# A change to a kernel

A Trainium2 kernel in raw Bass. Each change is traced through the code before it is run; then its result is given, and at the end why.

## The inputs

From the reference program:

~~~python
D_MODEL = 2048
BATCH = 1
SEQ = 256
DEPTH = 1
CHUNK = 64
Q_BLOCK = 128
HEAD_DIM = 128
D_MIX = D_MODEL
D_SB = D_MIX // 2
D_CH = D_MIX - D_SB
N_HEADS_SB = D_SB // HEAD_DIM
N_HEADS_CH = D_CH // HEAD_DIM
LEFT_CHUNKS = 8
BAND = LEFT_CHUNKS + 1
REL_CLIP = 256
N_REL = REL_CLIP + CHUNK
D_IN = 4 * D_SB + 4 * D_CH
NORM_EPS = 1e-6
NEG_BIG = -1e30
MLA_NOPE = 128
MLA_ROPE = 64
MLA_V = 128
MLA_HEADS = D_MODEL // MLA_V
MLA_Q_RANK = 768
MLA_KV_RANK = 512
MLA_QK = MLA_NOPE + MLA_ROPE
ROPE_THETA = 10000.0
SWA_HEAD_DIM = 64
SWA_HEADS = D_MODEL // SWA_HEAD_DIM
SWA_KV_HEADS = 4
SWA_GROUP = SWA_HEADS // SWA_KV_HEADS
WINDOW = 128
BLOCK = 128
REL_BUCKETS = 32
REL_MAX_DIST = 128
D_FF = 5632
CONV_WIDTH = 3
EPS = 1e-6
NEG = -1e30
MLA_IN = MLA_Q_RANK + MLA_KV_RANK + MLA_ROPE
SWA_Q = SWA_HEADS * SWA_HEAD_DIM
SWA_KV = SWA_KV_HEADS * SWA_HEAD_DIM
N_BRANCH = 2
IN_COLS = MLA_IN + SWA_Q + 2 * SWA_KV + N_BRANCH * D_MODEL
_drawn_inputs = setup_inputs
def setup_inputs(seed=0):
    out = dict(first_inputs(seed))
    for name, value in second_inputs(seed + 1).items():
        if name != "x":
            out[name + "_2"] = value
    return out
def setup_inputs(seed=0):
    import zlib
    import numpy as np
    out = dict(_drawn_inputs(seed))
    spreads = {}
    factors = {'norm_g': 6.122,
     'q_norm_g': 8.0,
     'k_norm_g': 8.0,
     'rel_bias': 8.0,
     'g_q_lat_2': 50.392,
     'g_kv_lat_2': 23.096,
     'sinks_2': 56.128,
     'conv_b_2': 200.0,
     'c_2': 3.509,
     'w_ada_2': 3.298,
     'b_ada_2': 8.0,
     'g_pre_mix_2': 8.0,
     'g_post_mix_2': 8.0,
     'w_in_2': 4.818,
     'w_uq_2': 5.144,
     'w_ukv_2': 4.839,
     'rel_bias_2': 44.38,
     'w_o_2': 4.82,
     'g_pre_ffn_2': 8.0,
     'g_post_ffn_2': 8.0,
     'w_up_2': 4.689,
     'conv_w_2': 4.679,
     'w_down_2': 4.686}
    for name, (base, spread) in spreads.items():
        noise = np.random.default_rng([zlib.crc32(name.encode()), seed]).standard_normal(out[name].shape)
        drawn = base * np.exp(spread * noise) if base else spread * noise
        out[name] = __import__('jax').numpy.asarray(drawn.astype(out[name].dtype))
    for name, factor in factors.items():
        out[name] = (out[name] * factor).astype(out[name].dtype)
    return out
~~~

## The kernel

This version passes the check below. Parts that the changes do not touch are left out, as marked.

~~~python
from contextlib import ExitStack, contextmanager
import numpy as np
import concourse.bass as bass
from concourse import mybir
F32 = mybir.dt.float32
F32R = mybir.dt.float32r
BF16 = mybir.dt.bfloat16
ALU = mybir.AluOpType
ACT = mybir.ActivationFunctionType
AX = mybir.AxisListType
ds = bass.ds
P = 128
SEQ = 256
ST = SEQ // P
D = 2048
KT = D // P
PANEL = 512
SLOTS = KT // 2
AHEAD = 3
RING = 4
# ... lines 21 to 27 left out
MLA_H, ROPE, Q_RANK, KV_RANK = 16, 64, 768, 512
# ... lines 29 to 40 left out
class Tally:
# ... lines 42 to 47 left out
        if self.i is not None and key in self.stride:
# ... lines 49 to 52 left out
    def ready(self, sem, k=1):
        return self._next(("ready", sem.name), k) + self.credits.get(sem.name, 0)
    def free(self, sem, k=1):
        return self._next(("free", sem.name), k)
    def skip(self, sem, k=1, what="ready"):
        self._next((what, sem.name), k)
    @contextmanager
    def loop(self, n, **strides):
        keys = {}
        for name, k in strides.items():
            what, sem = name.split("_", 1)
            keys[(what, sem)] = k
        before = dict(self.count)
# ... lines 66 to 74 left out
def block_kernel(nc, x, norm_g, w_in, q_norm_g, k_norm_g, rel_bias, w_out, c_2, w_ada_2, b_ada_2,
# ... lines 76 to 79 left out
    with ctx:
# ... lines 81 to 89 left out
        def sem(name):
            s = ctx.enter_context(nc.semaphore(name))
            semaphores[name] = s
            return s
# ... lines 94 to 96 left out
        aT = sb("aT", [P, KT, 2, SEQ], F32R)
# ... lines 98 to 145 left out
        ones = sb("ones", [P, P])
# ... lines 147 to 160 left out
        smx = sb("smx", [P, 28])
        sink = sb("sink", [P, SWA_H])
        minus_sink = sb("minus_sink", [P, ST, SWA_H])
        PS = ctx.enter_context(nc.psum_tensor("PS", [P, 8, 512], F32))
# ... lines 165 to 172 stand in the diff
        expanded = pT[0:SWA_H, 1, 0:383]
        conv_g = [s_sb[:, 0, 0:SEQ], pT[:, 0, 0:SEQ]]
        conv_u = [s_sb[:, 1, 0:SEQ], pT[:, 1, 0:SEQ]]
        halves = [[bias[:, 2 * SEQ * b + SEQ * k:2 * SEQ * b + SEQ * (k + 1)] for k in range(2)] for b in range(2)]
# ... lines 177 to 183 left out
        landed = [sem(f"landed{i}") for i in range(RING)]
        hi_ready, lo_ready = sem("hi_ready"), sem("lo_ready")
        chunk_used = sem("chunk_used")
        acc_ready = sem("acc_ready")
        acc_free = [sem("acc_free0"), sem("acc_free1")]
# ... lines 189 to 203 left out
        silu_ready = sem("silu_ready")
        act_step, dve_step, pool_step = sem("act_step"), sem("dve_step"), sem("pool_step")
        var_ready, std_ready = sem("var_ready"), sem("std_ready")
        x2_ready = sem("x2_ready")
# ... lines 208 to 214 stand in the diff
        o_ready, o_done = sem("o_ready"), sem("o_done")
        sums_b_ready, mean_b_ready, inv_b_ready = sem("sums_b_ready"), sem("mean_b_ready"), sem("inv_b_ready")
        sb_staged, sb_transposed, sb_qkT = sem("sb_staged"), sem("sb_transposed"), sem("sb_qkT")
        sb_zdone, sb_ln, sb_spdone, sb_cum = sem("sb_zdone"), sem("sb_ln"), sem("sb_spdone"), sem("sb_cum")
# ... lines 219 to 229 left out
        conv_b, conv_sum = sem("conv_b"), sem("conv_sum")
# ... lines 231 to 254 left out
        SKEW = 4
        UNITS = tuple((j, (s,)) for s in range(ST) for j in range(SKEW)) + \
            tuple((j, tuple(range(ST))) for j in range(SKEW, SLOTS))
        GROUPS = tuple((j, tuple(range(ST))) for j in range(SLOTS))
# ... lines 259 to 266 left out
        def due(slot, after, start, before):
            j, odd = divmod(slot - after, 2)
# ... lines 269 to 279 left out
        N_PANELS = 16 + 4 + 3 + 1 + 4 + 4 + 4 + 4
        UQ, N_UQ, N_UKV = 4 * (HD + ROPE), 4 * QT, 4 * VT
        @block.sync
        def _(sp):
            T = Tally(sp, credits)
            n_raw, n_ada, n_bias = [0], [0], [0]
            def load(src, first=False):
                m = n_raw[0]
                n_raw[0] += 1
                if not first:
                    sp.wait_ge(lo_ready, T.ready(lo_ready))
# ... lines 291 to 296 left out
                sp.dma_start(dst, src).then_inc(landed[m % RING], 16)
            def load_chunk(w, j, c0, first=False, width=PANEL):
                load(w[2 * P * j:2 * P * (j + 1), ds(c0, width)].rearrange("(k p) n -> p k n", p=P), first)
            def load_ada(row, c0):
                j = n_ada[0] % 2
                n_ada[0] += 1
                sp.wait_ge(ada_done, T.free(ada_done))
# ... lines 304 to 335 left out
            def chunk_bias(h):
                b = n_bias[0] % 2
                n_bias[0] += 1
                sp.wait_ge(bias_used, T.free(bias_used))
# ... lines 340 to 437 left out
        def _(pool):
# ... lines 439 to 472 left out
            def stage_sb(h):
                pool.wait_ge(sb_transposed, T.free(sb_transposed))
# ... lines 475 to 477 left out
            pool.wait_ge(acc_free[1], credits["acc_free1"] + 9)
# ... lines 479 to 482 left out
            pool.wait_ge(rows_T, 8 + SLOTS // 2)
# ... lines 484 to 508 left out
            pool.wait_ge(rows_ready, 4)
# ... lines 510 to 512 left out
            pool.wait_ge(acc_free[1], credits["acc_free1"] + 16 + 4 + 3)
# ... lines 514 to 523 left out
            def stage_mla(pair):
                pool.wait_ge(qk_transposed, T.free(qk_transposed))
# ... lines 526 to 533 left out
            def stage_swa(group, j):
                pool.wait_ge(qk_transposed, T.free(qk_transposed))
# ... lines 536 to 541 left out
            pool.wait_ge(acc_free[1], credits["acc_free1"] + 16 + 4 + 4 + 1)
            def window_bias(pair):
                b = pair % 2
                pool.wait_ge(bias_used, T.free(bias_used))
# ... lines 546 to 549 left out
            T.skip(bias_used, N_B, "free")
# ... lines 551 to 564 left out
            nc.gpsimd.dma_start(B_MIX, bass.AP(b_ada_2.tensor, GT1 * D, [[0, P], [1, D]])).then_inc(row_landed, 16)
            for s in range(ST):
                nc.gpsimd.dma_start(X[:, s, :], x1_dram[s * P:(s + 1) * P, :]).then_inc(x_again, 16)
            pool.wait_ge(rows_T, T_SEAM_4)
# ... lines 569 to 575 stand in the diff
            T = Tally(act, credits)
            n = [0]
            def split(width=PANEL):
                m = n[0]
                n[0] += 1
                act.wait_ge(landed[m % RING], T.ready(landed[m % RING], 16))
                act.wait_ge(chunk_used, T.free(chunk_used))
                nc.scalar.activation(part_of(w_hi, m, width), part_of(raw, m, width), ACT.Copy).then_inc(hi_ready, 1)
# ... lines 584 to 587 left out
            def square(src, total, scratch=None):
                width = src.shape[-1]
                dst = s_sb[:, :, :].rearrange("p a b -> p (a b)")[:, 0:width] if scratch is None else scratch[:, 0:width]
# ... lines 591 to 598 left out
            def columns_hi(j, dst, gain=None, shift=None, banks=B_T):
                act.wait_ge(rows_T, T.ready(rows_T))
                bank = PS[:, banks + j % 4, :]
                if gain is None:
                    last = nc.scalar.activation(dst[:, 2 * j:2 * j + 2, :], bank.rearrange("p (k t) -> p k t", k=2),
                                                ACT.Copy)
                else:
                    for k in range(2):
# ... lines 607 to 613 stand in the diff
                    act.wait_ge(aT_ready, before + u - 1)
                own = P * tiles[0]
                w = P * len(tiles)
                for k in range(2):
# ... lines 618 to 623 stand in the diff
                    if out is not None and slot == SLOTS - 1:
                        out()
                    split()
                    if slot <= SKEW:
                        scaled_unit(len(units) - SKEW + slot - 1, units, *seam)
            def after_T(kind, j=0):
                act.wait_ge(qk_transposed, T.ready(qk_transposed))
                act.wait_ge(scores_done, T.free(scores_done))
                if kind == "mla":
                    T.skip(scores_done, 1, "free")
# ... lines 634 to 642 left out
            def after_S(kind, i=None, j=None):
                act.wait_ge(nm_full, T.ready(nm_full))
                act.wait_ge(p_transposed, T.free(p_transposed))
                n = 2 if kind == "swa" else 1
                def by_tile(at):
# ... lines 648 to 657 left out
            def after_P(kind):
                act.wait_ge(p_transposed, T.ready(p_transposed))
                act.wait_ge(o_ready, T.free(o_ready))
# ... lines 661 to 663 left out
            def squares_b(p):
                for s in range(ST):
                    act.wait_ge(acc_free[s], T.ready(acc_free[s]))
# ... lines 667 to 670 left out
            def sb_T():
                act.wait_ge(sb_transposed, T.ready(sb_transposed))
                act.wait_ge(sb_zdone, T.free(sb_zdone))
                nc.scalar.activation(qkT[:, 0:SEQ], PS[:, B_T, 0:SEQ], ACT.Copy, scale=float(HD ** -0.5))
                nc.scalar.activation(qkT[:, SEQ:], PS[:, B_T, SEQ:], ACT.Copy).then_inc(sb_qkT, 1)
            def sb_Z(b):
                act.wait_ge(sb_zdone, T.ready(sb_zdone))
                act.wait_ge(sb_cum, T.free(sb_cum))
# ... lines 679 to 687 left out
            def sb_C(b):
                act.wait_ge(sb_cum, T.ready(sb_cum))
                act.wait_ge(sb_o_ready, T.free(sb_o_ready))
                nc.scalar.activation(pT[:, 0, 0:SEQ], PS[:, B_Z[b][0], 0:SEQ], ACT.Exp)
                nc.scalar.activation(pT[:, 1, 0:P], PS[:, B_Z[b][1], 0:P], ACT.Exp).then_inc(sb_w_done, 1)
            def products(s, chunks=SLOTS):
                if s == 0:
                    act.wait_ge(acc_ready, T.ready(acc_ready))
                else:
                    act.wait_ge(chunk_used, T.ready(chunk_used, chunks))
            def inv_x(s):
                return stat[:, 8 + s:9 + s]
            def copy_out(dst, chunks=SLOTS, row_scale=None):
                for s in range(ST):
                    products(s, chunks)
                    d = dst(s)
                    nc.scalar.activation(d, PS[:, s, 0:d.shape[-1]], ACT.Copy,
                                         scale=row_scale(s) if row_scale else 1.0).then_inc(acc_free[s], 1)
# ... lines 706 to 708 left out
            def gate(func, gates=GATES[1], row_scale=None):
                act.wait_ge(gates_used, T.free(gates_used))
                for s in range(ST):
                    products(s)
                    nc.scalar.activation(gates[:, s, :], PS[:, s, :], func,
                                         scale=row_scale(s) if row_scale else 1.0).then_inc(acc_free[s], 1)
# ... lines 715 to 827 left out
            def x1_squares(p):
                for s in range(ST):
                    act.wait_ge(acc_free[s], T.ready(acc_free[s]))
# ... lines 831 to 839 left out
            def last_x1_square(s):
                act.wait_ge(acc_free[s], T.ready(acc_free[s]))
# ... lines 842 to 866 left out
            for slot in range(SLOTS):
                if slot == SLOTS - 1:
                    for s in range(ST):
                        products(s)
                        nc.scalar.activation(KR[:, s, :], PS[:, s, LAT - 2 * PANEL - ROPE:LAT - 2 * PANEL], ACT.Copy)
                        nc.scalar.activation(LATR[:, s, 2 * PANEL:LAT], PS[:, s, 0:LAT - 2 * PANEL], ACT.Copy)\
                            .then_inc(acc_free[s], 1)
# ... lines 874 to 881 left out
            for e in range(2):
                part = slice(ROPE * e, ROPE * (e + 1))
# ... lines 884 to 886 left out
            for g in range(4):
                for k in range(QT):
                    if k == QT - 1:
# ... lines 890 to 893 left out
                        act.wait_ge(chunk_used, T.ready(chunk_used, QT))
# ... lines 895 to 897 left out
                    if g == 0 and k < 4:
                        part, s = divmod(k, ST)
                        act.wait_ge(acc_free[s], 1 + 16 + 4 + 3)
# ... lines 901 to 906 left out
            for g in range(4):
                for k in range(VT):
                    if k == VT - 1:
                        for s in range(ST):
                            if s == 0:
                                act.wait_ge(v_acc, g + 1)
                            else:
                                act.wait_ge(chunk_used, T.ready(chunk_used, VT))
# ... lines 915 to 938 left out
            def gained_squares(p, rows=range(ST)):
                for s in rows:
                    act.wait_ge(acc_free[s], 1 + N_PANELS - 4 + p + 1)
# ... lines 942 to 953 left out
            seam_4 = (GROUPS, T_SEAM_4, lambda k: gains[:, 1, k:k + 1], lambda k: mod[:, SH2, k:k + 1], B_UP1)
# ... lines 955 to 965 left out
            act.nop().then_inc(var_ready, 1)
            root(1, 1)
            gained_squares(3, [1])
            act.nop().then_inc(var_ready, 1)
# ... lines 970 to 976 stand in the diff
            scaled_unit(3, *seam_4)
            def cross(b, bank, parts=(0, 1)):
                if b == 0 and 1 in parts:
                    act.wait_ge(chunk_used, T.ready(chunk_used, SLOTS))
                for k in parts:
                    last = nc.scalar.activation(halves[b][k], PS[:, bank + 2 * k, SEQ:2 * SEQ], ACT.Copy)
                last.then_inc(conv_b, 1)
            def taps(pair, b, summed=None):
                act.wait_ge(conv_sum, summed or T.ready(conv_sum))
                act.wait_ge(y_done, T.free(y_done))
                for k, (dst, tile) in enumerate(((conv_g[b], pair), (conv_u[b], pair + FT))):
# ... lines 988 to 997 left out
            def up_panel(before, odd, last=False):
                for slot in range(SLOTS):
                    split()
                    if slot in (2, 3):
                        taps(before + slot - 2, slot - 2)
                    if slot < 2:
                        cross(slot, (0 if odd else B_UP1) + slot)
# ... lines 1005 to 1008 left out
                    if last and slot == 6:
                        act.wait_ge(spread_done, 3)
                        nc.scalar.activation(ADA_GT2, PS[:, 0:4, :].rearrange("p b n -> p (b n)"), ACT.Copy)\
                            .then_inc(g_copied, 1)
# ... lines 1013 to 1019 stand in the diff
                up_panel(i * 4 + 2, False)
            up_panel(40, True, last=True)
            for b in range(2):
                cross(b, B_UP1 + b, (1,))
            split()
            y_split(2, 0)
            for b in range(2):
                taps(42 + b, b, credits["conv_sum"] + FT + 2)
# ... lines 1028 to 1058 left out
        def _(dve):
            T = Tally(dve, credits)
            n = [0]
            def split(width=PANEL):
                m = n[0]
                n[0] += 1
                dve.wait_ge(hi_ready, T.ready(hi_ready))
                nc.vector.tensor_tensor(part_of(w_lo, m, width), part_of(raw, m, width),
                                        part_of(w_hi, m, width).bitcast(F32), ALU.subtract).then_inc(lo_ready, 1)
            def link(ins):
                ins.then_inc(dve_step, 1)
                dve.wait_ge(dve_step, T.ready(dve_step))
            give(dve, "acc_free0", "acc_free1", "ada_done", "s_read", "o_done", "bias_used", "conv_sum", "y_done", "gates_used",
                 "sb_o_done")
            def products(s, chunks=SLOTS):
                if s == 0:
                    dve.wait_ge(acc_ready, T.ready(acc_ready))
                else:
                    dve.wait_ge(chunk_used, T.ready(chunk_used, chunks))
            def gated(s, squares=False):
                if squares:
                    dve.wait_ge(gate_ready, T.ready(gate_ready))
                else:
                    dve.wait_ge(acc_free[s], T.ready(acc_free[s]))
# ... lines 1083 to 1086 left out
            def copy_out(dst, chunks=SLOTS):
                for s in range(ST):
                    products(s, chunks)
                    d = dst(s)
                    nc.vector.tensor_copy(d, PS[:, s, 0:d.shape[-1]]).then_inc(acc_free[s], 1)
            def scaled_out(dst):
                for s in range(ST):
                    products(s)
                    nc.vector.tensor_scalar(dst(s), PS[:, s, :], stat[:, 8 + s:9 + s], None, ALU.mult)\
                        .then_inc(acc_free[s], 1)
# ... lines 1097 to 1102 left out
            def ada(acc, half, kt):
# ... lines 1104 to 1106 left out
                part = acc[:, 1024 * half:1024 * (half + 1)]
                dve.wait_ge(ada_done, T.ready(ada_done, 0))
                nc.vector.scalar_tensor_tensor(out=part, in0=ada_raw[:, j, :], scalar=silu_c[:, ds(kt, 1)],
                                               in1=part, op0=ALU.mult, op1=ALU.add).then_inc(ada_done, 1)
                T.skip(ada_done)
# ... lines 1112 to 1118 stand in the diff
            def mod_sums(part, bank):
                dve.wait_ge(ada_cols, T.ready(ada_cols))
                total = tmp_b[:, 0, :]
                link(nc.vector.tensor_reduce(total, PS[:, bank:bank + 4, :].rearrange("p b (k n) -> p (b k) n", k=4),
                                             AX.X, ALU.add))
                nc.vector.tensor_tensor(mod[:, part, :], total, col[:, C_ADA + KT * part:C_ADA + KT * (part + 1)],
                                        ALU.add).then_inc(mod_ready, 1)
                T.skip(mod_ready)
            def gain(j, g, part):
                dve.wait_ge(mod_ready, T.ready(mod_ready, 0))
                nc.vector.scalar_tensor_tensor(out=gains[:, j, :], in0=mod[:, part, :], scalar=1.0,
                                               in1=col[:, g:g + KT], op0=ALU.add, op1=ALU.mult).then_inc(mod_ready, 1)
                dve.wait_ge(mod_ready, T.ready(mod_ready))
            def mean(at, widths, parts=1):
# ... lines 1133 to 1135 left out
                link(nc.vector.tensor_reduce(v, squares[:, 0:n * parts].rearrange("p (s j) -> p s j", s=n), AX.X,
# ... lines 1137 to 1153 left out
            def diagonal(s, at):
                nc.vector.tensor_scalar(diag[:, s, :], ident[:], stat[:, 8 + at:9 + at], None, ALU.mult)\
                    .then_inc(rows_ready, 1)
            def columns_lo(j, dst, hi, gain=None, banks=B_T):
                dve.wait_ge(aT_hi_ready, T.ready(aT_hi_ready))
                bank = PS[:, banks + j % 4, :]
                if gain is not None:
                    for k in range(2):
                        last = nc.vector.scalar_tensor_tensor(
                            out=dst[:, 2 * j + k, :], in0=bank[:, SEQ * k:SEQ * (k + 1)], scalar=gain(2 * j + k),
                            in1=hi[:, 2 * j + k, :].bitcast(F32), op0=ALU.mult, op1=ALU.subtract)
                    last.then_inc(aT_ready, 1)
                    T.skip(aT_ready)
                    return
                nc.vector.tensor_tensor(dst[:, 2 * j:2 * j + 2, :], bank.rearrange("p (k t) -> p k t", k=2),
                                        hi[:, 2 * j:2 * j + 2, :].bitcast(F32), ALU.subtract).then_inc(aT_ready, 1)
                T.skip(aT_ready)
            def turning(slot):
                if slot >= SLOTS - EARLY:
                    columns_lo(slot - (SLOTS - EARLY), aT_lo, aT_hi, banks=B_ROT)
            def turned_panel(beside, out):
                for slot in range(SLOTS):
# ... lines 1176 to 1178 left out
                    for j in LATE_COLUMNS[slot]:
                        columns_lo(j, aT_lo, aT_hi, banks=B_ROT)
                    beside(slot)
            def descending(at, n, heads=1):
# ... lines 1183 to 1195 stand in the diff
                for slot in range(1, SLOTS):
                    split()
                    if slot <= SKEW:
                        split_unit(len(units) - SKEW + slot - 1, units)
                    beside(slot)
            def softmax(kind, scale, i=None, j=None):
                b = None if j is None else j % 2
                dve.wait_ge(scores_done, T.ready(scores_done))
                dve.wait_ge(p_transposed, T.free(p_transposed))
# ... lines 1205 to 1209 left out
                for t, (lo, hi) in enumerate(((0, P), (P, 384))):
                    if kind == "mla":
                        mask = bias[:, lo:hi]
                    elif kind == "b":
                        mask = descending(2 * P * b, hi - lo)
                    else:
                        mask = descending(2 * BAND * b, hi - lo, 2)
# ... lines 1217 to 1254 left out
            def stage_b(h):
                dve.wait_ge(qk_transposed, T.free(qk_transposed))
# ... lines 1257 to 1385 left out
            nc.vector.nop().then_inc(rows_ready, 2)
            OUTP = dict(**DP, **ADA)
            def add_out(c0, bank=0, rows=range(ST)):
                dve.wait_ge(x_again, 32)
                for s in rows:
                    products(s)
                    nc.vector.tensor_tensor(X[:, s, ds(c0, PANEL)], X[:, s, ds(c0, PANEL)], PS[:, bank + s, :],
                                            ALU.add).then_inc(acc_free[s], 1)
# ... lines 1394 to 1537 left out
            nc.vector.nop().then_inc(rows_ready, 2)
# ... lines 1539 to 1553 left out
            def o_out(i, rows=range(ST)):
                cols = slice(PANEL * i, PANEL * (i + 1))
                for s in rows:
                    gated(s, squares=True)
                    nc.vector.tensor_tensor(MIX[:, s, cols], PS[:, 2 * ((i + 1) % 2) + s, :], G_MIX[:, cols],
                                            ALU.mult).then_inc(acc_free[s], 1)
            def dots(p, rows=range(ST)):
                cols = slice(PANEL * p, PANEL * (p + 1))
                for s in rows:
                    dve.wait_ge(acc_free[s], 1 + N_PANELS - 4 + p + 1)
# ... lines 1564 to 1579 left out
            def residual(s, *quarters):
                for q in quarters:
                    cols = slice(PANEL * q, PANEL * (q + 1))
                    nc.vector.scalar_tensor_tensor(out=X[:, s, cols], in0=MIX[:, s, cols], scalar=stat[:, 8 + s:9 + s],
                                                   in1=X[:, s, cols], op0=ALU.mult, op1=ALU.add).then_inc(x2_ready, 1)
            def mean_of_sum(s):
                dve.wait_ge(var_ready, T.ready(var_ready))
                inv, v = stat[:, 8 + s:9 + s], stat[:, 2 + s:3 + s]
                cross_sum, square_sum, part = smx[:, 4:5], smx[:, 5:6], smx[:, 6:7]
                nc.vector.tensor_scalar(part, inv, 1.0 / D, None, ALU.mult)
                link(nc.vector.tensor_reduce(smx[:, 4:6], sums[:, 8 * s:8 * s + 8].rearrange("p (q j) -> p q j", q=2),
                                             AX.X, ALU.add))
                link(nc.vector.scalar_tensor_tensor(out=part, in0=square_sum, scalar=part, in1=cross_sum,
                                                    op0=ALU.mult, op1=ALU.add))
                nc.vector.scalar_tensor_tensor(out=v, in0=part, scalar=inv, in1=stat[:, 6 + s:7 + s],
# ... lines 1595 to 1597 left out
            dots(3, [0])
            inverse_rms(0, 1)
            mean_of_sum(0)
            residual(0, 0)
# ... lines 1602 to 1609 stand in the diff
            inverse_rms(1, 1)
            mean_of_sum(1)
            residual(1, 0)
# ... lines 1613 to 1628 stand in the diff
                    last = nc.vector.tensor_tensor(halves[b][k], PS[:, bank + 2 * k, 0:SEQ], halves[b][k], ALU.add)
                last.then_inc(conv_sum, 1)
            def taps(pair, b):
                dve.wait_ge(conv_a, T.ready(conv_a))
                for tap, shift in ((1, 1), (0, 2)):
                    for k, (dst, tile) in enumerate(((conv_g[b], pair), (conv_u[b], pair + FT))):
                        last = nc.vector.scalar_tensor_tensor(
                            out=dst[:, shift:SEQ], in0=halves[b][k][:, 0:SEQ - shift],
                            scalar=col[:, ds(tile + (C_CONVW + P * tap), 1)], in1=dst[:, shift:SEQ],
                            op0=ALU.mult, op1=ALU.add)
                    if tap:
                        link(last)
                last.then_inc(conv_d, 1)
            def product(pair, b):
                dve.wait_ge(conv_s, T.ready(conv_s))
                nc.vector.tensor_tensor(YT[:, ds(pair, 1), :].rearrange("p a t -> p (a t)"), conv_g[b], conv_u[b],
# ... lines 1645 to 1649 left out
            def up_panel(before, odd, kt=None, last=False):
                for slot in range(SLOTS):
# ... lines 1652 to 1655 left out
                    if last and slot == 7:
                        for b in range(2):
                            up_sums(b, B_UP1 + b, (0,))
                    if slot in (1, 2):
                        up_sums(slot - 1, (0 if odd else B_UP1) + slot - 1)
                    if slot in (3, 4):
                        taps(before + (slot - 3), slot - 3)
                    if slot in (5, 6):
# ... lines 1664 to 1670 stand in the diff
                up_panel(i * 4, True, i * 2)
                up_panel(i * 4 + 2, False, i * 2 + 1)
            with T.loop(2, **UP) as i:
                up_panel(i * 4 + 32, True)
                up_panel(i * 4 + 34, False)
            up_panel(40, True, last=True)
            for b in range(2):
                up_sums(b, B_UP1 + b, (1,))
# ... lines 1679 to 1742 left out
        def _(pe):
# ... lines 1744 to 1752 left out
            def chunk(slot, kts, a_hi=None, a_lo=None, width=PANEL, k0=0, bank=0, wait=True):
# ... lines 1754 to 1756 left out
                pe.wait_ge(lo_ready, T.ready(lo_ready))
                wh = w_hi[:, m, :].rearrange("p (k n) -> p k n", k=2)
                wl = w_lo[:, m, :].rearrange("p (k n) -> p k n", k=2)
                for s in range(ST):
                    if slot == 0 and wait:
                        pe.wait_ge(acc_free[s], T.free(acc_free[s]))
# ... lines 1763 to 1768 left out
                mm.then_inc(chunk_used, 1)
            def row_by_row(slots, bank, ahead_of_last=None):
                at = [(n[0] + j) % RING for j in range(len(slots))]
                n[0] += len(slots)
                for s in range(ST):
                    for slot, m in zip(slots, at):
                        if s == 1 and slot == SLOTS - 1 and ahead_of_last is not None:
                            ahead_of_last()
                        wh = w_hi[:, m, :].rearrange("p (k n) -> p k n", k=2)
                        wl = w_lo[:, m, :].rearrange("p (k n) -> p k n", k=2)
                        if s == 0:
                            pe.wait_ge(lo_ready, T.ready(lo_ready))
# ... lines 1781 to 1784 left out
                        if s == 1:
                            mm.then_inc(chunk_used, 1)
                        elif slot == SLOTS - 1:
                            mm.then_inc(acc_ready, 1)
            def keep_busy(n, bank):
                for _ in range(n):
                    pe.transpose(PS[:, bank, 0:P], ident[:], ident[:])
            def transpose_group(j, src, scale=None, banks=B_T):
# ... lines 1793 to 1800 left out
                tr.then_inc(rows_T, 1)
            def scaled_rows(j, s, banks):
                for k in range(2):
                    mm = pe.matmul(PS[:, banks + j % 4, SEQ * k + P * s:SEQ * k + P * (s + 1)],
                                   X[:, s, P * (2 * j + k):P * (2 * j + k + 1)], diag[:, s, :], start=True, stop=True)
                return mm
            def unit_T(u, banks):
# ... lines 1808 to 1810 left out
                mm.then_inc(rows_T, 1)
# ... lines 1812 to 1814 left out
            def turning_panel(src, gated):
                base = T.ready(aT_ready, 0)
                for slot in range(SLOTS):
# ... lines 1818 to 1820 left out
                    if 4 < slot <= EARLY:
                        pe.wait_ge(aT_ready, base + slot - 4)
                    if slot in range(1, EARLY + 1):
                        transpose_group(slot - 1, src, banks=B_ROT)
            def turned_panel(src, step):
                base = T.ready(aT_ready, 8) - 8
                for slot in range(SLOTS):
                    pe.wait_ge(aT_ready, base + slot + 1)
                    step(slot, lambda n: pe.wait_ge(aT_ready, base + n))
                    if slot in (2, 3):
                        if slot == 2:
                            pe.wait_ge(rows_ready, T.ready(rows_ready, 2))
                        transpose_group(slot + 4, src, banks=B_ROT)
            def spread(acc, bank, parts):
                for b, part in enumerate(parts):
                    mm = pe.matmul(PS[:, bank + b, :], ones[:], acc[:, PANEL * part:PANEL * (part + 1)], start=True,
                                   stop=True)
                mm.then_inc(spread_done, 1)
            def ada_transpose(acc, bank):
                for k in range(KT):
                    tr = pe.transpose(PS[:, bank + k // 4, P * (k % 4):P * (k % 4 + 1)], acc[:, P * k:P * (k + 1)],
                                      ident[:])
# ... lines 1843 to 1850 stand in the diff
                pe.wait_ge(qkT_full, T.free(qkT_full))
                if kind == "mla":
                    for s in range(ST):
                        tr = pe.transpose(PS[:, B_S1, P * s:P * (s + 1)], stage_r[:, s, :], ident[:])
# ... lines 1855 to 1860 left out
            def mla_S(i, j):
                if j % 2 == 0:
                    pe.wait_ge(qkT_full, T.ready(qkT_full))
                pe.wait_ge(s_read, T.free(s_read))
# ... lines 1865 to 1871 left out
            def head_S(kind):
                pe.wait_ge(qkT_full, T.ready(qkT_full))
                pe.wait_ge(s_read, T.free(s_read))
# ... lines 1875 to 1881 left out
            def head_P(kind):
                pe.wait_ge(p_done, T.ready(p_done))
                pe.wait_ge(pT_full, T.free(pT_full))
# ... lines 1885 to 1888 left out
            def head_O(kind, v, heads=1, w=HD):
                pe.wait_ge(pT_full, T.ready(pT_full))
                pe.wait_ge(o_done, T.free(o_done))
# ... lines 1892 to 1897 left out
            def sb_T():
                pe.wait_ge(sb_staged, T.ready(sb_staged))
                pe.wait_ge(sb_qkT, T.free(sb_qkT))
# ... lines 1901 to 1904 left out
            def sb_Z(b):
                pe.wait_ge(sb_qkT, T.ready(sb_qkT))
                pe.wait_ge(sb_w_done, T.free(sb_w_done))
# ... lines 1908 to 1920 left out
            def sb_O(h):
                pe.wait_ge(sb_w_done, T.ready(sb_w_done))
                pe.wait_ge(sb_o_done, T.free(sb_o_done))
# ... lines 1924 to 1935 left out
            base = T.ready(aT_ready, 8) - 8
# ... lines 1937 to 1940 left out
            for slot in range(SLOTS):
                pe.wait_ge(aT_ready, base + slot + 1)
# ... lines 1943 to 2003 left out
            turned_panel(gated_heads, lambda slot, columns: chunk(slot, KT, bank=2, wait=False))
# ... lines 2005 to 2016 left out
            def rows_0_T():
                pe.wait_ge(rows_ready, T.ready(rows_ready))
                units_T(range(SKEW), B_T)
            row_by_row(range(SKEW, SLOTS), 0, rows_0_T)
            base = T.ready(aT_ready, len(UNITS)) - len(UNITS)
            at = [(n[0] + j) % RING for j in range(SKEW)]
            n[0] += SKEW
            for s in range(ST):
                pe.wait_ge(acc_free[s], T.free(acc_free[s]))
                for slot, m in zip(range(SKEW), at):
                    if s == 0:
                        pe.wait_ge(lo_ready, T.ready(lo_ready))
                    pe.wait_ge(aT_ready, base + SKEW * s + slot + 1)
                    wh = w_hi[:, m, :].rearrange("p (k n) -> p k n", k=2)
                    wl = w_lo[:, m, :].rearrange("p (k n) -> p k n", k=2)
# ... lines 2032 to 2035 left out
                    if s == 1:
                        mm.then_inc(chunk_used, 1)
                        unit_T(2 * SKEW + slot, B_T)
                    elif slot == SKEW - 2:
                        pe.wait_ge(rows_ready, T.ready(rows_ready))
# ... lines 2041 to 2043 left out
            for slot in range(SKEW, SLOTS):
                pe.wait_ge(aT_ready, base + SKEW + slot + 1)
# ... lines 2046 to 2050 left out
            base = T.ready(aT_ready, 5) - 5
            for slot in range(SLOTS):
                chunk(slot, KT)
                if slot < 5:
                    if slot == 4:
                        pe.wait_ge(aT_ready, base + 1)
                    transpose_group(slot, lambda s, k: LATR[:, s, P * k:P * (k + 1)])
            pe.wait_ge(aT_ready, base + 5)
# ... lines 2059 to 2077 left out
            for g in range(4):
                for kt in range(QT):
# ... lines 2080 to 2082 left out
                    pe.wait_ge(lo_ready, T.ready(lo_ready))
                    for a in range(2):
                        if first:
                            pe.wait_ge(q_out, 3 * g + a - 2) if g else pe.wait_ge(acc_free[a], T.free(acc_free[a], 0) + 1)
# ... lines 2087 to 2093 left out
                    mm.then_inc(chunk_used, 1)
# ... lines 2095 to 2104 left out
            for g in range(4):
                for kt in range(VT):
# ... lines 2107 to 2113 left out
                    pe.wait_ge(lo_ready, T.ready(lo_ready))
# ... lines 2115 to 2126 left out
                    mm.then_inc(chunk_used, 1)
# ... lines 2128 to 2143 left out
            def o_step(slot, columns):
                chunk(slot, KT, bank=2, wait=False)
                if slot == 2:
                    columns(EARLY)
# ... lines 2148 to 2154 left out
            for p in range(1, 3):
                for slot in range(SLOTS):
                    chunk(slot, KT, bank=2 * ((p + 1) % 2))
            for slot in range(SKEW):
# ... lines 2159 to 2169 stand in the diff
                wh, wl = up_views(m)
                bank = (B_UP1 if odd else 0) + 2 * (slot % 2)
                kt = 4 * (slot // 2)
                def wide(e, k):
                    pe.matmul(PS[:, bank + e, :], wh[:, k, P * e:P * (e + 1)], aT[:, kt + k, :, :], start=kt + k == 0,
                              stop=False)
                def narrow(e, k):
                    return pe.matmul(PS[:, bank + e, 0:SEQ], wl[:, k, P * e:P * (e + 1)], aT[:, kt + k, 0, :],
                                     start=False, stop=kt + k == KT - 1)
                if slot == 0:
# ... lines 2180 to 2187 stand in the diff
                        mm = narrow(e, k)
                mm.then_inc(chunk_used, 1)
            pe.wait_ge(rows_ready, T.ready(rows_ready))
# ... lines 2191 to 2212 stand in the diff
                        up_chunk(slot, odd)
            for slot in range(SLOTS):
                up_chunk(slot, True)
                if slot == 4:
                    pe.wait_ge(ada_done, credits["ada_done"] + 64 + 96 + 32)
                    pe.wait_ge(conv_sum, credits["conv_sum"] + FT - 2)
                    spread(ADA_GT2, 0, range(4))
            def down(j, at, s, half, first, last, used=False):
                for c in range(2):
                    cols = slice(PANEL * c, PANEL * (c + 1))
# ... lines 2223 to 2226 left out
                if used:
                    mm.then_inc(chunk_used, 1)
            def taken(k):
                n[0] += k
                return [(n[0] - k + j) % RING for j in range(k)]
            pe.wait_ge(g_copied, 1)
            at = taken(4)
            for s in range(ST):
                if s == 1:
                    pe.wait_ge(conv_sum, credits["conv_sum"] + FT + 2)
                for j in range(2):
                    if s == 0:
                        pe.wait_ge(y_ready, T.ready(y_ready))
                    for half in range(2):
                        if s == 0:
                            pe.wait_ge(lo_ready, T.ready(lo_ready))
                        down(2 + j, at[2 * j + half], s, half, j == 0, False, used=s == 1)
            with T.loop(FT // 2 - 2, ready_y_ready=2, ready_lo_ready=4) as i:
                for j in range(2):
                    pe.wait_ge(y_ready, T.ready(y_ready))
                    at = taken(2)
                    for s in range(ST):
                        for half in range(2):
                            if s == 0:
                                pe.wait_ge(lo_ready, T.ready(lo_ready))
                            down(j, at[half], s, half, False, False, used=s == 1)
            at = taken(4)
            for s in range(ST):
                for half in range(2):
                    for j in range(2):
                        if s == 0 and half == 0:
                            pe.wait_ge(y_ready, T.ready(y_ready))
                        if s == 0:
                            pe.wait_ge(lo_ready, T.ready(lo_ready))
# ... lines 2261 to 2304 left out
~~~

## The check

Each version is built for the chip and then run in the instruction-level simulator with its race detector on. The run must end, and the outputs must be finite and agree with the reference within bounds. A version can fail by a data race, a semaphore race, a deadlock, NaN or inf, wrong values, a read of memory that it has not written, or a refusal by the build. The simulator fills memory that was never written with NaN and refuses most reads of bytes that still belong to an earlier tile.

## Change 1, to the kernel above

~~~diff
--- before.py
+++ after.py
@@ -165,8 +165,8 @@
         B_T, B_S0, B_S1, B_P, B_O = 2, 3, 4, 5, 7
         B_G = 6
         B_UP1 = 4
-        ADA_W = PANEL // KT
-        B_MOD = 3
+        ADA_W = 2 * PANEL // KT
+        B_MOD = 2
         B_Z = ((4, 3), (6, 5))
         table = qkT[0:BUCKETS + 1, 0:SWA_H]
         hot = pT[0:BUCKETS + 1, 0, 0:383]
@@ -208,7 +208,7 @@
         rows_ready = sem("rows_ready")
         rows_T = sem("rows_T")
         aT_hi_ready, aT_ready = sem("aT_hi_ready"), sem("aT_ready")
-        scaled_ready = sem("scaled_ready")
+        scaled_ready, unit_hi = sem("scaled_ready"), sem("unit_hi")
         stage_full, qk_transposed, qkT_full = sem("stage_full"), sem("qk_transposed"), sem("qkT_full")
         scores_done, s_read, nm_full = sem("scores_done"), sem("s_read"), sem("nm_full")
         p_done, p_transposed, pT_full = sem("p_done"), sem("p_transposed"), sem("pT_full")
@@ -569,7 +569,7 @@
             nc.gpsimd.memset(ADA_GT2, 0.0).then_inc(acc_zeroed, 1)
             pool.wait_ge(acc_zeroed, 6)
             nc.gpsimd.dma_start(ADA_GT2[0:1, :], b_ada_2[:, GT2 * D:(GT2 + 1) * D]).then_inc(ffn_row_landed, 16)
-            pool.wait_ge(rows_ready, 8)
+            pool.wait_ge(x2_ready, 7)
             nc.gpsimd.dma_start(G_FFN, bass.AP(g_post_ffn_2.tensor, 0, [[0, P], [1, D]])).then_inc(ffn_row_landed, 16)
         @block.scalar
         def _(act):
@@ -607,7 +607,7 @@
                         last = nc.scalar.activation(dst[:, 2 * j + k, :], bank[:, SEQ * k:SEQ * (k + 1)],
                                                     ACT.Identity, bias=shift(2 * j + k), scale=gain(2 * j + k))
                 last.then_inc(aT_hi_ready, 1)
-            def scaled_unit(u, units, before, gain, shift, banks):
+            def scaled_unit(u, units, before, gain, shift, banks, by_tile=False):
                 j, tiles = units[u]
                 act.wait_ge(rows_T, T.ready(rows_T))
                 if u > 1:
@@ -618,6 +618,8 @@
                     last = nc.scalar.activation(scaled[u % 2][:, w * k:w * (k + 1)],
                                                 PS[:, banks + j % 4, SEQ * k + own:SEQ * k + own + w],
                                                 ACT.Identity, bias=shift(2 * j + k), scale=gain(2 * j + k))
+                    if by_tile and k == 0:
+                        last.then_inc(scaled_ready, 1)
                 last.then_inc(scaled_ready, 1)
             def rest_of_first_panel(units, *seam, out=None):
                 for slot in range(1, SLOTS):
@@ -970,7 +972,7 @@
             root(3, 1)
             split()
             act.wait_ge(mod_ready, T.ready(mod_ready, 4))
-            scaled_unit(0, *seam_4)
+            scaled_unit(0, *seam_4, by_tile=True)
             scaled_unit(1, *seam_4)
             split()
             scaled_unit(2, *seam_4)
@@ -1013,7 +1015,16 @@
                     if last and slot == 7:
                         for b in range(2):
                             cross(b, B_UP1 + b, (0,))
-            rest_of_first_panel(*seam_4)
+            split()
+            split()
+            scaled_unit(4, *seam_4)
+            scaled_unit(5, *seam_4)
+            for _ in range(3):
+                split()
+            scaled_unit(6, *seam_4)
+            scaled_unit(7, *seam_4)
+            split()
+            split()
             with T.loop(10, **{k: 4 * v for k, v in LANDED.items()}, free_chunk_used=16,
                         ready_chunk_used=16, ready_conv_sum=4, free_y_done=4, ready_conv_d=4) as i:
                 up_panel(i * 4, True)
@@ -1112,7 +1123,7 @@
             n_ada = [0]
             def mod_columns(part):
                 dve.wait_ge(ada_cols, T.ready(ada_cols))
-                columns = PS[:, B_MOD, :].rearrange("p (k n) -> p k n", k=KT)[:, :, 0]
+                columns = PS[:, B_MOD:B_MOD + 2, :].rearrange("p b (k n) -> p (b k) n", k=KT // 2)[:, :, 0]
                 nc.vector.tensor_tensor(mod[:, part, :], columns, mod[:, part, :], ALU.add)\
                     .then_inc(mod_ready, 1)
                 T.skip(mod_ready)
@@ -1183,13 +1194,16 @@
                 whole = bias[:, :]
                 return bass.AP(whole.tensor, whole.offset + at + n - 1,
                                [list(whole.ap[0])] + ([[BAND, heads]] if heads > 1 else []) + [[-1, n]])
-            def split_unit(u, units=UNITS):
+            def split_unit(u, units=UNITS, by_tile=False):
                 j, tiles = units[u]
                 own, w = P * tiles[0], P * len(tiles)
-                dve.wait_ge(scaled_ready, T.ready(scaled_ready))
                 whole = scaled[u % 2][:, 0:2 * w].rearrange("p (k t) -> p k t", k=2)
                 hi, lo = [t[:, 2 * j:2 * j + 2, own:own + w] for t in (aT_hi, aT_lo)]
-                link(nc.vector.tensor_copy(hi, whole))
+                for part in (slice(0, 1), slice(1, 2)) if by_tile else (slice(0, 2),):
+                    dve.wait_ge(scaled_ready, T.ready(scaled_ready))
+                    nc.vector.tensor_copy(hi[:, part, :], whole[:, part, :]).then_inc(unit_hi, 1)
+                    T.skip(unit_hi)
+                dve.wait_ge(unit_hi, T.ready(unit_hi, 0))
                 nc.vector.tensor_tensor(lo, whole, hi.bitcast(F32), ALU.subtract).then_inc(aT_ready, 1)
                 T.skip(aT_ready)
             def rest_of_first_panel(beside, units=UNITS):
@@ -1602,8 +1616,6 @@
             inverse_rms(2, 1)
             diagonal(0, 2)
             residual(0, 1)
-            split()
-            residual(0, 2, 3)
             row_mean(1, 4, 4)
             o_out(3, [1])
             dots(3, [1])
@@ -1613,16 +1625,16 @@
             mod_columns(SH2)
             inverse_rms(3, 1)
             diagonal(1, 3)
+            split()
+            split_unit(0, GROUPS, by_tile=True)
+            split_unit(1, GROUPS)
             residual(1, 1)
             split()
-            split_unit(0, GROUPS)
-            split_unit(1, GROUPS)
+            split_unit(2, GROUPS)
+            split()
+            split_unit(3, GROUPS)
+            residual(0, 2)
             residual(1, 2)
-            split()
-            split_unit(2, GROUPS)
-            residual(1, 3)
-            split_unit(3, GROUPS)
-            split()
             def up_sums(b, bank, parts=(0, 1)):
                 dve.wait_ge(conv_b, T.ready(conv_b))
                 for k in parts:
@@ -1664,7 +1676,18 @@
                         product(before + (slot - 5), slot - 5)
                     if slot in (0, 7) and kt is not None:
                         ada(ADA_GT2, slot // 7, kt)
-            rest_of_first_panel(lambda slot: None, GROUPS)
+            split()
+            split_unit(4, GROUPS)
+            split()
+            split_unit(5, GROUPS)
+            residual(0, 3)
+            residual(1, 3)
+            split()
+            split()
+            split_unit(6, GROUPS)
+            split_unit(7, GROUPS)
+            for _ in range(3):
+                split()
             dve.wait_ge(ffn_row_landed, 32)
             UP = dict(ready_hi_ready=16, ready_conv_b=4, ready_conv_a=4, ready_dve_step=4, ready_conv_s=4)
             with T.loop(8, **UP, ready_ada_landed0=32, ready_ada_landed1=32, ready_ada_done=4) as i:
@@ -1843,8 +1866,9 @@
                 tr.then_inc(ada_cols, 1)
             def ada_reduce(acc):
                 for k in range(KT):
-                    mm = pe.matmul(PS[:, B_MOD, ADA_W * k:ADA_W * (k + 1)], acc[:, P * k:P * (k + 1)], ones[:, 0:ADA_W],
-                                   start=True, stop=True)
+                    at = ADA_W * (k % (KT // 2))
+                    mm = pe.matmul(PS[:, B_MOD + k // (KT // 2), at:at + ADA_W], acc[:, P * k:P * (k + 1)],
+                                   ones[:, 0:ADA_W], start=True, stop=True)
                 mm.then_inc(ada_cols, 1)
             def head_T(kind, j=0):
                 pe.wait_ge(stage_full, T.ready(stage_full))
@@ -2159,11 +2183,12 @@
                 chunk(slot, KT)
             row_by_row(range(SKEW, SLOTS), 0)
             pe.wait_ge(ada_done, credits["ada_done"] + 64 + 96)
-            pe.wait_ge(acc_free[1], 1 + N_PANELS - 1)
+            for s in range(ST):
+                pe.wait_ge(acc_free[s], 1 + N_PANELS - 1)
             ada_reduce(ADA_SH2[1])
             def up_views(m):
                 return [t[:, m, :].rearrange("p (k n) -> p k n", k=4) for t in (w_hi, w_lo)]
-            def up_chunk(slot, odd, columns=None):
+            def up_chunk(slot, odd):
                 m = n[0] % RING
                 n[0] += 1
                 pe.wait_ge(lo_ready, T.ready(lo_ready))
@@ -2180,8 +2205,6 @@
                     T.free(conv_sum)
                     pe.wait_ge(conv_sum, T.free(conv_sum))
                 for k in range(4):
-                    if columns is not None and k % 2 == 0:
-                        columns(2 * (slot // 2) + k // 2)
                     for e in range(2):
                         wide(e, k)
                     for e in range(2):
@@ -2191,22 +2214,61 @@
             for j in range(SKEW):
                 pe.wait_ge(x2_ready, 1 + j // 2)
                 scaled_rows(j, 0, B_UP1)
-            keep_busy(10, 2)
             pe.wait_ge(rows_ready, T.ready(rows_ready))
-            for j in range(SKEW):
-                pe.wait_ge(x2_ready, 5 + j // 2)
+            pe.wait_ge(x2_ready, 3)
+            for j in range(2):
                 scaled_rows(j, 1, B_UP1).then_inc(rows_T, 1)
+            pe.wait_ge(acc_free[0], 1 + N_PANELS)
+            pe.wait_ge(acc_free[1], 1 + N_PANELS)
+            keep_busy(4, 0)
             base = T.ready(aT_ready, len(GROUPS)) - len(GROUPS)
+            def up_chunk_by_parts(slot):
+                m = n[0] % RING
+                n[0] += 1
+                ready = T.ready(lo_ready)
+                wh, wl = up_views(m)
+                bank = 2 * (slot % 2)
+                if slot == 0:
+                    T.free(conv_sum)
+                    pe.wait_ge(conv_sum, T.free(conv_sum))
+                pe.wait_ge(hi_ready, ready)
+                for pair in range(2):
+                    j = 2 * (slot // 2) + pair
+                    ks = (2 * pair, 2 * pair + 1)
+                    for k in ks:
+                        kt = 4 * (slot // 2) + k
+                        pe.wait_ge(unit_hi, len(UNITS) + (1 + k if j == 0 else 2 + j))
+                        for e in range(2):
+                            pe.matmul(PS[:, bank + e, 0:SEQ], wh[:, k, P * e:P * (e + 1)], aT[:, kt, 0, :],
+                                      start=kt == 0, stop=False)
+                    pe.wait_ge(lo_ready, ready)
+                    for k in ks:
+                        kt = 4 * (slot // 2) + k
+                        for e in range(2):
+                            pe.matmul(PS[:, bank + e, 0:SEQ], wl[:, k, P * e:P * (e + 1)], aT[:, kt, 0, :],
+                                      start=False, stop=False)
+                    pe.wait_ge(aT_ready, base + j + 1)
+                    for k in ks:
+                        kt = 4 * (slot // 2) + k
+                        for e in range(2):
+                            mm = pe.matmul(PS[:, bank + e, SEQ:2 * SEQ], wh[:, k, P * e:P * (e + 1)], aT[:, kt, 1, :],
+                                           start=False, stop=kt == KT - 1)
+                mm.then_inc(chunk_used, 1)
             for slot in range(SLOTS):
+                if slot % 2 == 0:
+                    up_chunk_by_parts(slot)
+                else:
+                    up_chunk(slot, False)
                 if slot == 0:
-                    pe.wait_ge(acc_free[0], 1 + N_PANELS)
-                    pe.wait_ge(acc_free[1], 1 + N_PANELS)
-                up_chunk(slot, False, lambda j: pe.wait_ge(aT_ready, base + j + 1))
-                if slot < SKEW:
-                    pe.wait_ge(x2_ready, 7 + slot // 2)
-                    for s in range(ST):
-                        mm = scaled_rows(SKEW + slot, s, B_UP1)
-                    mm.then_inc(rows_T, 1)
+                    pe.wait_ge(x2_ready, 4)
+                    for j in range(2, SKEW):
+                        scaled_rows(j, 1, B_UP1).then_inc(rows_T, 1)
+                if slot in (2, 4):
+                    pe.wait_ge(x2_ready, 4 + slot)
+                    for j in range(2 + slot, 4 + slot):
+                        for s in range(ST):
+                            mm = scaled_rows(j, s, B_UP1)
+                        mm.then_inc(rows_T, 1)
             with T.loop(10, ready_lo_ready=16, free_conv_sum=4) as i:
                 for odd in (True, False):
                     for slot in range(SLOTS):
~~~

### Trace

1. The hunks in order.
 - `ADA_W` goes from 32 to 64 and `B_MOD` from 3 to 2, so PSUM banks 2 and 3 take part.
 - New semaphore `unit_hi`.
 - Pool: the G_FFN load waits `x2_ready` 7 instead of `rows_ready` 8.
 - ACT `scaled_unit` gains `by_tile`, an extra `scaled_ready` after k=0. Unit 0 of seam 4 uses it. ACT's `rest_of_first_panel(*seam_4)` is unrolled.
 - DVE `mod_columns` reads two banks. `split_unit` uses `unit_hi` instead of `link`.
 - DVE tail: the `residual`, `split` and `split_unit` calls are reordered, and `rest_of_first_panel` is unrolled.
 - PE: `ada_reduce` covers two banks and both `acc_free` are awaited; `up_chunk` loses `columns`; new `up_chunk_by_parts`; `scaled_rows` reordered; `keep_busy` moved to bank 0.

2. Mod columns. `at = ADA_W * (k % 8)` gives 0..448, with 64 wide ending at 512, in bank 2 for k=0..7 and bank 3 for k=8..15. `ones[:, 0:64]` fits in [P,P]. The read `"p b (k n) -> p (b k) n"` with k=8 steps 64, and a bank is 8*64, so the merge is regular and column 64k is taken. Bank 2 was last read by `o_out(2)` (2*((2+1)%2)=2); both `acc_free[s]` are awaited at `1 + N_PANELS - 1`, which covers it. `keep_busy(4, 0)` follows both `acc_free` waits at `1 + N_PANELS`, so panel 3's banks 0 and 1 are drained. Any other call of `ada_reduce` is among lines left out.

3. Does slot 1 of the up panel overwrite banks 2 and 3 before `mod_columns(SH2)` reads them? ACT waits `mod_ready` before `scaled_unit(0)`, DVE's `unit_hi` follows that, and PE slot 0 waits `unit_hi` before slot 1. Closed.

4. `unit_hi` numbers. UNITS has 2*4+4=12 entries, one increment each. Seam 4 then gives unit 0 counts 13 and 14, unit 1 count 15, unit 2 count 16. PE waits `len(UNITS) + (1 + k if j == 0 else 2 + j)`: 13, 14, then 15 for j=1, 16 for j=2, and 21 for j=7. These agree. `dve.wait_ge(unit_hi, T.ready(unit_hi, 0))` orders the subtract after the copies. `scaled_ready` has two increments and two waits for unit 0, each matched to its k half.

5. PSUM bits in `up_chunk_by_parts`. The kt=0 high product has `start=True`, which the Trainium skill's PSUM page says clears the whole 2 KiB bank's bits over the written quadrants. The low columns SEQ:2*SEQ then find clear bits and overwrite at kt=0, and add afterwards. Each e has its own bank. Bank is 0 because only even slots come here, matching `up_chunk`. `stop` on the low product only is harmless on hardware, as last_mm has no effect there. Closed.

6. `x2_ready` on DVE: (0,0)=1, (0,1)=2, (1,0)=3, (1,1)=4, (0,2)=5, (1,2)=6, (0,3)=7, (1,3)=8. PE: j=0,1 of row 0 wait 1, j=2,3 wait 2; row 1 j=0,1 wait 3; after slot 0, wait 4 for j=2,3; after slot 2, wait 6 for j=4,5; after slot 4, wait 8 for j=6,7. Each quarter is 512 columns, hence j//2, so every read is covered. `rows_T` gets 2+2+2+2=8. Banks 4 and 5 are rewritten by j=4,5 after slot 0's `aT_ready` waits on units 0 and 1; banks 6 and 7 after slot 2's on units 2 and 3. Pool's wait for 7 means row 0 of MIX has been read in full; the layout of `G_FFN` is left out.

7. Count of `split()` calls, which must match on ACT, DVE and, by `n[0] += 1`, PE, since `hi_ready` and `lo_ready` move one per call.
 - ACT: the hunk at 970 changes no split. Old rest: `for slot in range(1, SLOTS)` makes 7. New: 2, then 3 in the loop, then 2, again 7. Net change 0.
 - PE: eight chunks in the first up panel, four by parts (slots 0,2,4,6) and four by `up_chunk`, each taking one `T.ready(lo_ready)`. Net change 0.
 - DVE old: one after `residual(0, 1)`; one after `residual(1, 1)`; one after `residual(1, 2)`; one after `split_unit(3, GROUPS)`; that is 4, plus 7 in `rest_of_first_panel`, total 11.
 - DVE new: one after `diagonal(1, 3)`, one after `residual(1, 1)`, one after `split_unit(2, GROUPS)`, that is 3. Then one before unit 4, one before unit 5, two before unit 6, three in the final loop, that is 7. Total 10.

8. Is the missing one made up elsewhere? The hunk at 1602 goes from 8 lines to 6 and loses `split()` and `residual(0, 2, 3)`. The hunk at 1613 keeps 16 lines, with three splits before and three after. `rest_of_first_panel` on DVE has one `split()` per slot, seven slots, and the lambda beside it does nothing. No other DVE hunk touches a split. The Vector engine is short by one.

9. What does a short count do? Each DVE split takes its own next m and waits `T.ready(hi_ready)`, so DVE stays consistent with itself and merely runs one chunk behind. By the time of `residual(0, 1)`, row 0 of the last mix panel needed all its chunks, so the calls from there on are u0, u1 and so on: the old code reached u10, the new one u9.

10. Does the first panel still run? PE slot 0 needs lo of u0 (first split) and units 0 and 1. Slot 1 needs u1, slot 2 u2 with units 2 and 3, slot 3 u3. Slot 4 needs u4 with units 4 and 5, whose splits precede `residual(0, 3)`. Slot 6 needs u6 with units 6 and 7, and slot 7 u7. ACT's u4 and u5 need only slots 0 and 1 used. All of it moves, so the hang need not occur here.

11. In the later panels the lag of one persists. It creates no stale read: PE's `pe.wait_ge(lo_ready, T.ready(lo_ready))` and SP's `sp.wait_ge(lo_ready, ...)` count real completions. At the last weight chunk at the latest, PE's final `lo_ready` wait asks for one more than DVE ever gives. `lo_ready` is incremented only by DVE's `split`, and the last chunk has no such call. PE then stops in the down projection, and DVE and ACT waits on its sums stop with it.

12. Weighing: banks, bits, `unit_hi`, `x2_ready` and `rows_T` all close. The dropped DVE `split()` is certain on every schedule and raises no race first, because every consumer waits on the count. A small doubt remains over left-out DVE lines, but the diff leaves those unaltered. The forecast is a hang on `lo_ready`.

Verdict before the run: it deadlocks (chance of passing: 4 in 100).

### Result

The version deadlocked.

~~~text
DeadlockException: Deadlock detected!
simulate(): machine quiescent with 60 timeline(s) still parked — deadlock:
  core 0 I-13928: parked on SemWait { wait: SyncWait { sync_type: semaphore, id: 105, ant_name: Some("lo_ready"), wait_mode: sem_ge_imm, wait_value: Some(624), wait_reg: None }, receive_overhead_ns: 29 }
  core 0 I-139
~~~

## Trying a fix

Steps 7, 8 and 11 found this fault: the message, cut after its first entry, has I-13928 parked on `lo_ready` for 624, matching the Vector engine's lost `split()`. The repair restores it at its old place after `residual(0, 1)`, so every later call again serves the chunk the kernel needs.

~~~diff
--- before.py
+++ after.py
@@ -1617,4 +1617,5 @@
             diagonal(0, 2)
             residual(0, 1)
+            split()
             row_mean(1, 4, 4)
             o_out(3, [1])
~~~

The Vector engine again makes eleven calls by the end of the first up panel: two before unit 0, two more before unit 3, seven after. Chunk 4 needs only slot 0 used, chunk 8 only slot 4, whose units 4 and 5 come earlier, so no cycle appears. A pass is likely. Chance of passing: 90 in 100.

The patched version passed the check.

The run confirms that one more Vector `split()` ends the hang and that the check finds nothing behind it. It does not single out the place of the call, nor prove any hunk alone, and the patched version was not run on a chip. The patch cures the fault and adds no order beyond the missing work. It gives up one removed line: a split again stands ahead of `row_mean(1, 4, 4)`. By the code, a second `split()` directly before `split_unit(0, GROUPS, by_tile=True)` would also restore the count.

## Why change 1 failed

The rule comes from the code: the increments of `lo_ready` must reach the highest count that any of its waits asks for. Before the change the Vector engine's calls, with those inside `rest_of_first_panel`, kept step with the weight chunks that PE takes. A chip would hang too (not run); the Trainium skill's page on debugging hangs lists unsatisfiable semaphore waits as a cause.

The trace in hindsight. The forecast was right. Steps 7 and 8 decided it, and the recount agrees with their totals. Step 9's labels u0 to u10 lean on left-out Vector lines, though the difference of one does not. Step 11's place for the stop, the last weight chunk, fits the parked `lo_ready` wait. The pass of the patched version settles, for the simulator only, the doubts closed in steps 2 to 6 on `unit_hi`, `x2_ready`, the banks and the mod columns.

To carry over. When a shared helper loop is unrolled and its calls are moved on several engines, recount the calls per engine before and after, because one lost producer `split()` may surface only at the last wait on its semaphore.
